# Block of two feed-forward layers, paged latent attention, convolution, final norm

A Trainium2 kernel in Tile, and a series of changes to it. Each change is traced through the code, then its result is given.

The kernel runs a feed-forward block, a mixer of latent attention (prompt and paged samples) and a depthwise convolution, a second feed-forward block and a final norm. Python generators with a modelled clock decide the order in which instructions are written. Products with the streamed weights use three float32r matmuls on high and low parts, and later feed-forward units use seven half-size products over combinations that `Combos` and `seven` form. Weights stream through `wr`, `wh` and `wl` with three buffers each, long-lived tiles share the tags in `slots`, and `MF` and `bank` rotate through eight PSUM banks. Tile orders readers and writers and reuses a slot after the last accessor of its tile.

## The inputs

The reference program's inputs, by name, type and shape:

~~~text
x_prompt: float32 [1, 512, 1024]
x_sample: float32 [8, 4, 1024]
cache_kv_latent: float32 [1, 320, 128, 256]
cache_k_rope: float32 [1, 320, 128, 32]
state_conv: float32 [1, 8, 30, 512]
page_table: int32 [8, 32]
meta_tokens: float32 [16, 1024]
ffn1_norm: float32 [1, 1024]
ffn1_w_gate: float32 [1, 1024, 2816]
ffn1_w_up: float32 [1, 1024, 2816]
ffn1_w_down: float32 [1, 2816, 1024]
mix_norm: float32 [1, 1024]
w_in: float32 [1, 1024, 1568]
q_norm: float32 [1, 256]
w_uq: float32 [1, 256, 768]
kv_norm: float32 [1, 256]
w_uk: float32 [1, 256, 8, 64]
w_uv: float32 [1, 256, 8, 64]
conv_w: float32 [1, 31, 512]
conv_b: float32 [1, 512]
conv_ln_g: float32 [1, 512]
conv_ln_b: float32 [1, 512]
attn_grp_norm: float32 [1, 512]
conv_grp_norm: float32 [1, 512]
w_out: float32 [1, 1024, 1024]
ffn2_norm: float32 [1, 1024]
ffn2_w_gate: float32 [1, 1024, 2816]
ffn2_w_up: float32 [1, 1024, 2816]
ffn2_w_down: float32 [1, 2816, 1024]
final_norm: float32 [1024]
~~~

## The kernel

This version passes the check below. Parts that the changes do not touch are left out, as marked.

~~~python
from contextlib import ExitStack
import concourse.bass as bass
import concourse.tile as tile
from concourse import mybir
from concourse._compat import with_exitstack
F32 = mybir.dt.float32
F32R = mybir.dt.float32r
I32 = mybir.dt.int32
AF = mybir.ActivationFunctionType
ALU = mybir.AluOpType
AX = mybir.AxisListType
D = 1024
KD = 8
FF = 2816
NF = 22
GROUPS = (8, 7, 7)
PLAIN1 = 5
PLAIN = 4
NP = 528
NS = 32
T = NP + NS
H2 = T // 2
HP2 = NP // 2
META = 16
NQ = T - META
HQ = NQ // 2
S0 = NQ - NS
H = 8
QT = 128
CW = 31
EPS = 1e-6
SCALE = 96.0 ** -0.5
NPOOL = 320
NEG = -1.0e30
PAD = CW - 1 - META
SEG = PAD + NP
GL = SEG + 8 * (CW - 1 + 4)
NORM0 = 12.5
NORM_LAT = 2.2
RS_LAT = 4.05
LAT_LAT = 1.5
SC_LAT = 4.41
PT_LAT = 0.82
US_LAT = 4.96
UP_LAT = 0.5
CS_LAT = 1.73
CN_LAT = 8.16
AN_LAT = 3.71
TAP_PACE = 0.75
PAGE_TIME = 6.62
AHEAD = 3
NEW_AT = 9
WORKERS = 2
PAGE_LAT = 2.04
WEIGHT_TIME = 0.0
LAST_W = 30
STEPS = "q0k1plr23ue4567"
PLAN = [c for c in STEPS if c not in "pe"]
QS_LAT = 1.23
QN_LAT = 2.12
QL_LAT = 0.96
QB_LAT = 1.7
QSPLIT = 10
BANKS = dict(mm=4, sa=2, nr=2)
BANK_OF = dict(mm="mm", nr="nr", sa="sa", pr="mm")
ENDS = [0, 0, 0, 1, 0, 0, 0, 0, 1, 1, 1, 1, 1, 1, 1, 1]
C_ID = 0
C_MASK = C_ID + 128
C_SMASK = C_MASK + 128
C_END = C_SMASK + 64
P_F1 = 0
P_MIX = 8
P_Q = 16
P_KV = 18
P_AG = 20
P_CG = 24
P_F2 = 28
P_FIN = 36
P_CB = 44
P_LG = 48
P_LB = 52
P_CWT = 56
P_END = P_CWT + 4 * CW
def v2(ap):
    return ap.rearrange("p (a b) -> p a b", a=2)
# ... lines 86 to 115 left out
):
    nc = tc.nc
    PS = bass.MemoryType.PSUM
    const = ctx.enter_context(tc.tile_pool(name="const", bufs=1))
    arena = ctx.enter_context(tc.tile_pool(name="arena", bufs=8))
    tmp = ctx.enter_context(tc.tile_pool(name="tmp", bufs=8))
    wpool = ctx.enter_context(tc.tile_pool(name="wpool", bufs=3))
    small = ctx.enter_context(tc.tile_pool(name="small", bufs=2))
    dram = ctx.enter_context(tc.tile_pool(name="dram", bufs=1, space=bass.MemoryType.DRAM))
    ps_s = ctx.enter_context(tc.tile_pool(name="ps_s", bufs=1, space=PS))
    slots = {"hq": 4, "x": 8, "y": 8, "z": 5, "w": 4, "g": 4}
    def U(tag, shape, dt=F32, name="u"):
        return arena.tile(shape, dt, tag=tag, bufs=slots[tag], name=name)
    def Tm(shape=None, name="t"):
        return tmp.tile(shape or [128, T], F32, tag="t", bufs=10, name=name)
    def MM(name="mm", who="mm"):
        return [SS([128, 512], name, who) for _ in range(2)]
    turn = [t for t in BANKS for _ in range(BANKS[t])]
    def MF():
        out = []
        for _ in range(2):
            turn.append(turn.pop(0))
            out.append(ps_s.tile([128, 512], F32, tag=turn[-1], bufs=BANKS[turn[-1]], name="mm"))
        return out
    def halves(fn, dst, ps, *srcs, r=slice(0, 128), n=HQ):
        for a in range(2):
            c = slice(a * n, a * n + n)
            last = fn(dst[:, c], ps[a][r, 0:n], *(x[:, c] for x in srcs))
        return last.ins
    def SS(shape, name="ss", who="mm"):
        return ps_s.tile(shape, F32, tag=BANK_OF[who], bufs=BANKS[BANK_OF[who]], name=name)
    def v_mul(o, i, x):
        return nc.vector.tensor_tensor(out=o, in0=i, in1=x, op=ALU.mult)
    def s_copy(o, i):
        return nc.scalar.activation(out=o, in_=i, func=AF.Copy)
    def S1(name, n=1, who=""):
        return small.tile([128, n], F32, tag=f"s{n}{who if n == 1 else ''}", bufs={1: {"": 2, "a": 12}.get(who, 8), NS: 2, 256: 4}[n], name=name)
    cst = const.tile([128, C_END], F32, name="cst")
    par = const.tile([128, P_END], F32, name="par")
    ones_c = const.tile([128, 128], F32, name="ones_c")
    unit = const.tile([128, 128], F32R, name="unit")
    lowm = const.tile([128, 1], F32, name="lowm")
    hlb = const.tile([128, 4], F32, name="hlb")
    epsb = const.tile([128, 1], F32, name="epsb")
    pg_sb = const.tile([8, 32], I32, name="pg_sb")
    pr_sb = const.tile([128, 64], I32, name="pr_sb")
    ln_sb = const.tile([128, 1], I32, name="ln_sb")
    ident = cst[:, C_ID:C_ID + 128]
    def col(c):
        return par[:, c:c + 1]
    stream = []
    def add_w(ap, n):
        stream.append((ap, n))
    def add_ffn(gu, dn, apart=0, plain=NF):
        f0 = 0
        for nf in GROUPS:
            for f in range(f0, f0 + nf):
                add_w(gu[f], 2048 if f < plain else 0)
            for d in range(KD - (apart if f0 + nf == NF else 0)):
                add_w(dn[d, :, 128 * f0:128 * (f0 + nf)], 128 * nf)
            f0 += nf
    add_ffn(f1_gu, f1_d, 0, PLAIN1)
    for c in PLAN:
        for ap, n in {"q": [(w_in_t[0], 1024), (w_in_t[1], 1024)],
                      "k": [(w_in_t[2], 1024)], "l": [(w_in_t[3], 1024)], "r": [(w_r_t, 512)],
                      "u": [(w_uq_t[0], 1024), (w_uq_t[1], 1024)]}.get(c) or [(w_in_t[4 + int(c, 16)], 1024)]:
            add_w(ap, n)
    add_w(w_uk_t, 1024)
    add_w(w_uv_t, 1024)
    for d, e in [(d, 1) for d in range(KD)] + [(d, 0) for d in range(KD)]:
        add_w(w_out_t[d, :, 512 * e:512 * e + 512], 512)
    add_ffn(f2_gu, f2_d, 2, PLAIN)
    subs = []
    for i, (ap, n) in enumerate(stream):
        for c0 in range(0, n, 512):
            subs.append((i, c0, min(512, n - c0)))
# ... lines 192 to 199 left out
    def w_dma(upto):
        while st["dma"] < min(upto, len(subs)):
# ... lines 202 to 211 left out
            t = wpool.tile([128, n], F32, tag="wr", bufs=3, name="wr")
# ... lines 213 to 216 left out
    def w_split(upto):
        while st["split"] < min(upto, len(subs)):
# ... lines 219 to 221 left out
            if n == 0:
                splits[j] = seven(*subs[j][0:2])
                st["split"] += 1
                w_dma(j + 8)
                continue
            raw = raws.pop(j)
            hi = wpool.tile([128, n], F32R, tag="wh", bufs=3, name="wh")
            lo = wpool.tile([128, n], F32R, tag="wl", bufs=3, name="wl")
            nc.scalar.activation(out=hi, in_=raw, func=AF.Copy)
            nc.gpsimd.tensor_tensor(out=lo, in0=raw, in1=hi.bitcast(F32), op=ALU.subtract)
            splits[j] = (hi, lo)
            st["split"] += 1
            w_dma(j + 4)
    def seven(i, m):
        a = raws[i, "a"]
        (a11, a21), (a12, a22) = [[t[:, j] for j in range(2)] for t in a]
        w = {0: a11, 4: a11, 5: a12, 6: a22}[m] if m in (0, 4, 5, 6) else raws[i, "s"]
        hi = wpool.tile([128, 512], F32R, tag="wh", bufs=3, name="wh")
        lo = wpool.tile([128, 512], F32R, tag="wl", bufs=3, name="wl")
        nc.scalar.activation(out=hi, in_=w, func=AF.Copy)
        nc.vector.tensor_tensor(out=lo, in0=w, in1=hi.bitcast(F32), op=ALU.subtract)
        if m == 0:
            raws[i, "s"] = U("x", [128, 512], F32, "ws")
        if m < 4:
            t = raws[i, "s"]
            out, x, y, op = [(t, a21, a22, ALU.add), (t, t, a11, ALU.subtract), (t, a12, t, ALU.subtract),
                             (a11, a11, a21, ALU.subtract)][m]
            nc.vector.tensor_tensor(out=out, in0=x, in1=y, op=op)
        if m == 3:
            raws.pop((i, "s"))
        if m == 6:
            raws.pop((i, "a"))
        return hi, lo
    class Weights:
        def __init__(self):
            self.i = st["use"]
            self.j = first_sub[self.i]
            st["use"] += 1
        def at(self, c, n=128):
            j = self.j + c // 512
            c %= 512
            w_split(j + 1)
            hi, lo = splits[j]
            return hi[:, c:c + n], lo[:, c:c + n]
        def product(self, m):
            w_split(self.j + m + 1)
            return splits[self.j + m]
        def spent(self, m):
            splits.pop(self.j + m)
            w_split(self.j + m + 4)
        def done(self, c):
            j = self.j + c // 512
            splits.pop(j)
            w_split(j + 4)
    def mm3(ps, wh, wl, xh, xl, n, first, last, m=128):
        for o, pairs in ((0, ((wh, xh), (wh, xl))), (1, ((wl, xh),))):
            for j, (w, x) in enumerate(pairs):
# ... lines 279 to 286 left out
    class Ev:
        def __init__(self):
            self.at = None
            self.val = None
        def set(self, val=None, after=0.0):
            self.at = clock[0] + after
            self.val = val
        @property
        def ready(self):
            return self.at is not None and self.at <= clock[0]
    class Sleep:
        def __init__(self, us):
            self.us = us
# ... lines 300 to 303 left out
    def spawn(gen, prio):
        serial[0] += 1
        procs.append([prio, serial[0], clock[0], None, gen])
    def run():
        while procs:
# ... lines 309 to 321 left out
            if not ready:
                assert nxt is not None, "processes wait for each other"
                clock[0] = nxt
                continue
# ... lines 326 to 341 left out
    def rsqrt(ssums, oi, q, t0=0, site=0, scale=1.0, times=1.0):
# ... lines 343 to 350 left out
        r = tmp.tile([128, 3, q], F32, tag="r", bufs=1, name="r")
# ... lines 352 to 357 left out
        rr = tmp.tile([128, q], F32R, tag="rr", bufs=1, name="rr")
        last_rsqrt[0] = nc.vector.scalar_tensor_tensor(out=rr, in0=r1, scalar=lowm[:, 0:1], in1=r0, op0=ALU.mult, op1=ALU.add)
        return rr
    def newton3(p1, r0, r1, rx, scale=1.0, times=1.0):
        x = rx
        i = r1.bitcast(I32)
        nc.vector.tensor_scalar(out=x, in0=p1, scalar1=scale, scalar2=EPS, op0=ALU.mult, op1=ALU.add)
        nc.vector.tensor_scalar(out=i, in0=x.bitcast(I32), scalar1=1, scalar2=None, op0=ALU.logical_shift_right)
        nc.vector.tensor_scalar(out=r0.bitcast(I32), in0=i, scalar1=-1.0, scalar2=1597463007.0, op0=ALU.mult, op1=ALU.add)
        for n in range(3):
            f = times if n == 2 else 1.0
            nc.vector.tensor_tensor(out=r1, in0=x, in1=r0, op=ALU.mult)
            nc.vector.scalar_tensor_tensor(out=r1, in0=r1, scalar=-0.5 * f, in1=r0, op0=ALU.mult, op1=ALU.mult)
            nc.vector.scalar_tensor_tensor(out=r0, in0=r1, scalar=1.5 * f, in1=r0, op0=ALU.add, op1=ALU.mult)
    def newton(p1, r0, r1, scale=1.0):
        nc.scalar.activation(out=r0, in_=p1, func=AF.Sqrt, scale=scale, bias=epsb[:, 0:1])
        nc.vector.reciprocal(out=r0, in_=r0)
        nc.vector.scalar_tensor_tensor(out=r1, in0=p1, scalar=EPS / scale, in1=r0, op0=ALU.add, op1=ALU.mult)
        nc.vector.scalar_tensor_tensor(out=r1, in0=r1, scalar=-0.5 * scale, in1=r0, op0=ALU.mult, op1=ALU.mult)
        nc.vector.scalar_tensor_tensor(out=r0, in0=r1, scalar=1.5, in1=r0, op0=ALU.add, op1=ALU.mult)
    def warm(n):
        ps = SS([128, 128], "warm")
        for _ in range(n):
            nc.tensor.matmul(out=ps, lhsT=ones_c, rhs=ones_c, start=True, stop=True)
    def spread(rb, r0):
        q = r0.shape[-1]
        for j in range(4):
            r = slice(32 * j, 32 * j + 2)
            p2 = SS([128, q], "p2", "nr")
            nc.tensor.matmul(out=p2, lhsT=unit[r], rhs=r0[r], start=True, stop=True, tile_position=(32 * j, 0))
            if j % 2 == 0:
                nc.scalar.activation(out=rb[:, q * j:q * j + q], in_=p2, func=AF.Copy)
            else:
                nc.vector.tensor_copy(out=rb[:, q * j:q * j + q], in_=p2)
    def rsqrt_proc(get_ssum, oi, ev, n=NQ, site=0, scale=1.0, times=1.0):
        q = n // 4
        r0 = rsqrt(get_ssum(), oi, q, 0, site, scale, times)
        yield 0.3
        yield Sleep(RS_LAT)
        rb = tmp.tile([128, n], F32, tag="rb", bufs=2, name="rb")
        spread(rb, r0)
        yield 0.95
        ev.set(rb)
    def rsqrt_after(us, get_ssum, oi, n, site):
        ev = Ev()
        def norm():
            yield Sleep(us)
            yield from rsqrt_proc(get_ssum, oi, ev, n, site)
        spawn(norm(), 0)
        return ev
    def square(part, after=None, pool=False):
        sq = Tm([128, part.shape[-1]], "sq")
        if pool:
            ins = nc.gpsimd.tensor_tensor(out=sq, in0=part, in1=part, op=ALU.mult)
        else:
            ins = nc.scalar.activation(out=sq, in_=part, func=AF.Square)
        if after is not None:
            tc.add_manual_dep(ins.ins, after.ins.name, mybir.DependencyInfo(
                mybir.DependencyClass.NoSync, mybir.DependencyReason.DATA), reason="the products wait for less")
        return sq
    def accumulate(s, part, after=None, pool=False):
        sq = square(part, after, pool)
        if s is not None:
            nc.vector.tensor_tensor(out=sq, in0=s, in1=sq, op=ALU.add)
        return sq
    hs = [None] * 4
    def hk(k):
        return hs[k // 2][:, k % 2]
    class Split:
        def __init__(self, gain, n):
            self.g = gain
            self.n = n
            self.x = [None] * KD
            self.ssum = None
            self.ev = None
# ... lines 433 to 442 left out
        def square(self, k, after=None, pool=False):
            self.ssum = accumulate(self.ssum, hk(k), after, pool)
            if k == KD - 1 and self.g != P_FIN:
                self.ev = rsqrt_after(NORM0 if self.g == P_F1 else NORM_LAT, lambda: [self.ssum], 0, self.n, {P_F1: 0, P_MIX: 1, P_F2: 7}[self.g])
    class Evict:
        def __init__(self, ev, most=2):
            self.ev = ev
            self.most = most
            self.q = []
        def add(self, fn):
            self.q.append(fn)
            self.flush()
        def flush(self):
            if self.ev.ready:
                for fn in self.q:
                    fn()
                self.q = []
        def room(self):
            self.flush()
            if len(self.q) >= self.most:
                yield self.ev
                self.flush()
        def drain(self):
            if self.q:
                yield self.ev
                self.flush()
    anchors = []
    def late(inst):
        tc.add_manual_dep(inst.ins, (anchors.pop(0) if len(anchors) > 1 else anchors[0]).name, mybir.DependencyInfo(
            mybir.DependencyClass.Sync, mybir.DependencyReason.DATA), reason="not before the mixers come near")
        return inst
    class Combos:
        def __init__(self, xs):
            self.xs = xs
            self.n = xs.n // 2
            self.tag = "w" if xs.n == T else "hq"
            self.at = {}
            self.sums = [{} for _ in range(4)]
        def split(self, k, names, src, tag):
            t = U(tag, [128, 2, src.shape[-1]], F32R, "xc")
            nc.scalar.activation(out=t[:, 0], in_=src, func=AF.Copy)
            nc.vector.tensor_tensor(out=t[:, 1], in0=src, in1=t[:, 0].bitcast(F32), op=ALU.subtract)
            for i, name in enumerate(names):
                c = slice(i * self.n, i * self.n + self.n)
                self.at[name, k] = t[:, 0, c], t[:, 1, c]
        def steps(self):
            n = self.n
            for k in range(4):
                x, sums = {}, self.sums[k]
                def norm(i, k=k, x=x):
                    x[i] = Tm([128, 2 * n], "xn")
                    nc.vector.scalar_tensor_tensor(out=x[i], in0=hk(k + 4 * i), scalar=col(self.xs.g + k + 4 * i),
                                                   in1=self.xs.ev.val, op0=ALU.mult, op1=ALU.mult)
                def add(i, j, a, b, op=ALU.subtract, x=x, sums=sums):
                    if i not in sums:
                        sums[i] = Tm([128, 2, n], "xt")
                    nc.vector.tensor_tensor(out=sums[i][:, j], in0=a(), in1=b(), op=op)
                def b(i, j, x=x):
                    return lambda: x[i][:, j * n:j * n + n]
                def t(i, j, sums=sums):
                    return lambda: sums[i][:, j]
                yield lambda: norm(0)
                yield lambda: self.split(k, ["b11"], x[0][:, 0:n], "g")
                yield lambda: norm(1)
                yield lambda: (add(0, 0, b(0, 1), b(0, 0)), add(0, 1, b(1, 1), t(0, 0)))
                yield lambda: self.split(k, ["t1", "t2"], sums[0].rearrange("p a b -> p (a b)"), "z" if k < 2 else self.tag)
                yield lambda: (add(1, 0, b(1, 1), b(0, 1)), add(1, 1, b(1, 0), t(0, 1)))
                yield lambda: (self.split(k, ["b21", "b22"], x[1], "z" if k < 2 else self.tag), x.clear(), sums.pop(0))
                if k == 0:
                    yield lambda: self.last(0, "z")
        def last(self, k, tag="x"):
            self.split(k, ["t3", "t4"], self.sums[k].pop(1).rearrange("p a b -> p (a b)"), tag)
    def seven_unit(w, cb, n, hid, late):
        def bank():
            turn.append(turn.pop(0))
            return ps_s.tile([128, n], F32, tag=turn[-1], bufs=BANKS[turn[-1]], name="mm")
        def mm(m, ps, name, first):
            wh, wl = w.product(m)
            for k in range(4):
                xh, xl = cb.at[name, k]
                c = slice(128 * k, 128 * k + 128)
                for j, (w_, x) in enumerate(((wh, xh), (wh, xl), (wl, xh))):
                    nc.tensor.matmul(out=ps, lhsT=w_[:, c], rhs=x, start=first and k == 0 and j == 0, stop=k == 3 and j == 2,
                                     skip_group_check=True)
                yield 0.376
            w.spent(m)
            if late:
                cb.last(late.pop(0))
        def snap(src):
            s = Tm([128, n], "sn")
            nc.scalar.activation(out=s, in_=src, func=AF.Copy)
            return s
        def add(out, a, b):
            nc.vector.tensor_tensor(out=out, in0=a, in1=b, op=ALU.add)
        b1, b2, b3 = bank(), bank(), bank()
        g = Tm([128, 2 * n], "gu")
        yield from mm(0, b1, "b11", True)
        s1 = snap(b1)
        yield from mm(1, b2, "t1", True)
        s5 = snap(b2)
        yield from mm(2, b1, "t2", False)
        u2 = snap(b1)
        yield from mm(3, b2, "b22", False)
        add(g[:, n:], b2, u2)
        u2 = None
        yield from mm(4, b1, "t3", False)
        add(b2, b1, s5)
        s5 = None
        yield from mm(5, b3, "b21", True)
        add(g[:, 0:n], b3, s1)
        s1 = b3 = None
        last_silu[0] = nc.scalar.activation(out=g, in_=g, func=AF.Silu)
        yield from mm(6, b1, "t4", False)
        hv = Tm([128, 2 * n], "hv")
        for a, ps in ((0, b1), (1, b2)):
            c = slice(a * n, a * n + n)
            nc.vector.tensor_tensor(out=hv[:, c], in0=g[:, c], in1=ps, op=ALU.mult)
        x = U("y", [128, 2, 2 * n], F32R, "hid")
        nc.scalar.activation(out=x[:, 0], in_=hv, func=AF.Copy)
        nc.vector.tensor_tensor(out=x[:, 1], in0=hv, in1=x[:, 0].bitcast(F32), op=ALU.subtract)
        hid.append(x)
    def ffn(xs, hook, tail=None, plain=NF):
        ev = Evict(xs.ev, 1)
        n = xs.n // 2
        cb = steps = None
        late = [1, 2, 3]
        f_all = 0
        for gi, nf in enumerate(GROUPS):
            hid = []
            for f in range(nf):
                f_all += 1
                if f_all > plain:
                    yield from ev.drain()
                    xs.x = None
                    yield from seven_unit(Weights(), cb, n, hid, late)
                    continue
                gu = []
                w = Weights()
                pair = [MF()]
                for kh in range(2):
                    for j in range(2):
                        if len(pair) == j:
                            yield from ev.room()
                            pair.append(MF())
                        for k in range(4 * kh, 4 * kh + 4):
                            mm3(pair[j], *w.at(1024 * kh + 512 * j + 128 * (k % 4)), xs.x[k][:, 0], xs.x[k][:, 1], n,
                                k == 0, k == KD - 1)
                            yield 0.715
                            ev.flush()
                            if plain < NF and xs.ev.ready:
                                if cb is None:
                                    cb = Combos(xs)
                                    steps = cb.steps()
                                if (step := next(steps, None)) is not None:
                                    step()
                        w.done(1024 * kh + 512 * j)
                    if f_all == plain:
                        for k in range(4 * kh, 4 * kh + 4):
                            xs.x[k] = None
                def evict(pair=pair, gu=gu):
                    for j in range(2):
                        t = Tm([128, 2 * n], "gu")
                        halves(v_mul, t, pair[j], xs.ev.val, n=n)
                        if j == 0:
                            last_silu[0] = nc.scalar.activation(out=t, in_=t, func=AF.Silu)
                        gu.append(t)
                    x = U("y", [128, 2, 2 * n], F32R, "hid")
                    hv = Tm([128, 2 * n], "hv")
                    nc.vector.tensor_tensor(out=hv, in0=gu[0], in1=gu[1], op=ALU.mult)
                    nc.scalar.activation(out=x[:, 0], in_=hv, func=AF.Copy)
                    nc.gpsimd.tensor_tensor(out=x[:, 1], in0=hv, in1=x[:, 0].bitcast(F32), op=ALU.subtract)
                    hid.append(x)
                ev.add(evict)
            yield from ev.drain()
            if gi == len(GROUPS) - 1:
                xs.x = cb = None
                table = nc.scalar.activation(out=S1("first"), in_=epsb, func=AF.Sqrt)
                tc.add_manual_dep(table.ins, last_silu[0].ins.name, mybir.DependencyInfo(
# ... lines 621 to 651 left out
    def latent_tile(src, ev, c, j, t0=0):
        yield from ev.room()
        ps = yield from proj(src, 128, t0)
        ev.add(lambda: halves(v_mul, c[:, j], ps, src.ev.val[:, t0:T], n=(T - t0) // 2))
        yield 0.715
# ... lines 657 to 678 left out
    def acc(ct):
        return acc2[ct // 2][:, ct % 2]
# ... lines 681 to 684 left out
        def evict():
            z = Tm(name="z")
            if j == 1:
                halves(v_mul, z, ps, src.ev.val, n=H2)
                nc.scalar.activation(out=z, in_=z, func=AF.Tanh, scale=0.5)
            else:
                halves(lambda o, i, x: nc.vector.scalar_tensor_tensor(out=o, in0=i, scalar=0.5, in1=x, op0=ALU.mult, op1=ALU.mult),
                       z, ps, src.ev.val, n=H2)
            zs.append(z)
# ... lines 694 to 713 left out
    def scaled(a, gain, r, out=None):
        out = a if out is None else out
        nc.vector.scalar_tensor_tensor(out=out, in0=a, scalar=col(gain), in1=r, op0=ALU.mult, op1=ALU.mult)
        return out
    def split(a, eng, tag):
        o = U(tag, [128, 2, NQ], F32R, "mix")
        nc.scalar.activation(out=o[:, 0], in_=a, func=AF.Copy)
        eng.tensor_tensor(out=o[:, 1], in0=a, in1=o[:, 0].bitcast(F32), op=ALU.subtract)
        return o[:, 0], o[:, 1]
    def conv_proc():
        last_tap = None
        for ct in range(4):
# ... lines 726 to 730 left out
            seg = g[:, SEG:GL].rearrange("p (b s) -> p b s", b=8)
            asm = a[:, S0:NQ].rearrange("p (b s) -> p b s", b=8)
            taps = par[:, P_CWT + ct * CW:P_CWT + (ct + 1) * CW]
            for b in range(0, 8, 4):
                x = seg[:, b:b + 4, 0:4]
                x = bass.AP(tensor=x.tensor, offset=x.offset, ap=[*x.ap, [1, CW]])
                t = Tm([128, 4, 4, CW], "win")
                nc.gpsimd.tensor_tensor(out=t, in0=x, in1=taps.unsqueeze(1).unsqueeze(1).to_broadcast([128, 4, 4, CW]),
                                        op=ALU.mult)
                nc.vector.tensor_reduce(out=asm[:, b:b + 4], in_=t, op=ALU.add, axis=AX.X)
                t = None
            nc.vector.tensor_scalar(out=a[:, S0:NQ], in0=a[:, S0:NQ], scalar1=col(P_CB + ct), scalar2=None, op0=ALU.add)
            for tp in range(CW):
                w = col(P_CWT + ct * CW + tp)
                if tp == 0:
                    first_tap = nc.vector.tensor_scalar(out=a[:, 0:S0], in0=g[:, 0:S0], scalar1=w, scalar2=col(P_CB + ct),
                                                        op0=ALU.mult, op1=ALU.add)
                    if last_tap is not None:
                        tc.add_manual_dep(first_tap.ins, last_tap.ins.name, mybir.DependencyInfo(
                            mybir.DependencyClass.NoSync, mybir.DependencyReason.DATA), reason="one channel block at a time")
                else:
                    last_tap = nc.vector.scalar_tensor_tensor(out=a[:, 0:S0], in0=g[:, tp:S0 + tp], scalar=w, in1=a[:, 0:S0],
                                                   op0=ALU.mult, op1=ALU.add)
                yield Sleep(TAP_PACE)
            glu[ct] = None
            conv_sum(ct)
        spawn(conv_tail(), 0)
    def conv_sum(ct):
        if ct == 1:
            csum[0] = U("g", [128, NQ], F32, "cs")
            nc.gpsimd.tensor_tensor(out=csum[0], in0=acc(0), in1=acc(1), op=ALU.add)
        elif ct > 1:
            nc.gpsimd.tensor_tensor(out=csum[0], in0=csum[0], in1=acc(ct), op=ALU.add)
    def conv_tail():
        yield Sleep(CS_LAT)
        for a_ in range(2):
            mu = SS([128, HQ], "mu", "nr")
            nc.tensor.matmul(out=mu, lhsT=ones_c, rhs=csum[0][:, a_ * HQ:a_ * HQ + HQ], start=True, stop=True)
            for ct in range(4):
                a = acc(ct)[:, a_ * HQ:a_ * HQ + HQ]
                nc.vector.tensor_tensor(out=a, in0=a, in1=mu, op=ALU.subtract)
            yield 0.48
            yield Sleep(1.5)
        csum[0] = None
        s = [square(acc(ct)) for ct in range(4)]
        yield Sleep(CN_LAT)
        ev = Ev()
        yield from rsqrt_proc(lambda: s, 2, ev, site=4)
        s = []
        yield Sleep(1.0)
        for ct in range(4):
            a = acc(ct)
            nc.vector.scalar_tensor_tensor(out=a, in0=a, scalar=col(P_LG + ct), in1=ev.val, op0=ALU.mult, op1=ALU.mult)
            t = Tm([128, NQ], "th")
            nc.scalar.activation(out=t, in_=a, func=AF.Tanh, scale=0.5, bias=hlb[:, ct:ct + 1])
            nc.vector.tensor_scalar(out=a, in0=a, scalar1=col(P_LB + ct), scalar2=None, op0=ALU.add)
            nc.vector.scalar_tensor_tensor(out=a, in0=t, scalar=1.0, in1=a, op0=ALU.add, op1=ALU.mult)
            s.append(square(a))
            yield Sleep(0.8)
        yield Sleep(CN_LAT)
        ev = Ev()
        yield from rsqrt_proc(lambda: s, 2, ev, site=5, scale=0.25, times=0.5)
        s = None
        yield Sleep(1.0)
        for ct in range(4):
            t = scaled(acc(ct), P_CG + ct, ev.val, Tm([128, NQ], "cg"))
            if ct % 2 == 1:
                acc2[ct // 2] = None
            conv_out[ct] = split(t, nc.gpsimd, "x" if ct == 2 else "z")
            yield Sleep(0.8)
        conv_done.set(None, 2.0)
    qlat = const.tile([128, 2, 2, 128], F32, name="qlat")
    qbd = const.tile([128, 2, 128], F32, name="qbd")
    kr = const.tile([64, T], F32, name="kr")
# ... lines 805 to 807 left out
    ccs = const.tile([128, 2, NS], F32, name="ccs")
    ot = [None, None]
    o_acc = [const.tile([128, 256], F32, name=f"o_acc{g}") for g in range(2)]
# ... lines 811 to 813 left out
    NCHUNK = 16
    last_page = [None]
    def load_chunk(i, after=None):
# ... lines 817 to 819 left out
        rope = small.tile([128, 2, 128], F32, tag="rope", bufs=AHEAD + 1, name="rope")
        tiles = [U("w" if i % 3 == 0 and i <= LAST_W else "y", [128, 2, 512], F32, "page") for _ in range(4)]
        for pg in range(2):
# ... lines 823 to 834 left out
            for b in range(4):
                last_page[0] = nc.sync.dma_start(out=tiles[b][:, pg], in_=pool_c[bass.ds(vals[b], 1)].rearrange("o p c -> p (o c)")).ins
                if after is not None and pg == 0:
                    tc.add_manual_dep(last_page[0], after.name, mybir.DependencyInfo(mybir.DependencyClass.Sync, mybir.DependencyReason.DATA), reason="slots")
# ... lines 839 to 871 left out
    def chunk_pt(p):
        pt = SS([128, 2, 128], "pt", "sa")
        for pg in range(2):
            nc.tensor.transpose(out=pt[:, pg], in_=p[:, 128 * pg:128 * pg + 128], identity=ident)
        pts = S1("pts", 256)
        nc.scalar.activation(out=pts, in_=pt.rearrange("p a b -> p (a b)"), func=AF.Copy)
        return pts
# ... lines 879 to 891 left out
    def add_o(g, ob, al):
        if al is None:
            nc.vector.tensor_copy(out=o_acc[g], in_=ob)
        else:
            nc.vector.scalar_tensor_tensor(out=o_acc[g], in0=o_acc[g], scalar=al[:, 0:1], in1=ob, op0=ALU.mult, op1=ALU.add)
# ... lines 897 to 991 left out
    def keys(j):
        return (0, META) if j == 0 else (META + QT * (j - 1), QT)
    def v_of(j, hd):
        r = slice(32 * (hd % 2), 32 * (hd % 2) + META) if j == 0 else slice(0, QT)
        c = 64 * (hd // 2) if j == 0 else 64 * hd
        return vt[j // 2][r, j % 2, c:c + 64]
    def prompt_kv(ch, cl):
# ... lines 999 to 1013 left out
        for j in range(5):
# ... lines 1015 to 1024 left out
            if j > 0:
                nc.scalar.activation(out=vt[j // 2][:, j % 2], in_=ps, func=AF.Copy)
            else:
                for o in range(2):
                    nc.scalar.activation(
                        out=vt[0][32 * o:32 * o + n, 0, 0:256].rearrange("p (h c) -> p h c", c=64),
                        in_=ps[0:n].rearrange("p (h o c) -> p o h c", o=2, c=64)[:, o], func=AF.Copy)
            yield 1.3
        w.done(0)
        w.done(512)
    def unit_scores(i, qp, p, t):
        nk = META + QT * (t + 1)
        out = []
        rl = small.tile([QT, 2, 64], F32, tag=f"dgl{i}", bufs=1, name="rl")
        for o in range(2):
            rows = 96 if o == 0 else 128
            parts = [(0, nk)] if nk <= 512 else [(0, HP2), (HP2, nk)]
            ss = []
            for k0, k1 in parts:
                ps = SS([128, 512], "s", "pr")[:, 0:k1 - k0]
                nc.tensor.matmul(out=ps, lhsT=qp[p][0:rows, o, QT * t:QT * t + QT], rhs=kp[p][0:rows, o, k0:k1], start=True, stop=True)
                ss.append(ps)
            k0 = nk - QT - parts[-1][0]
            dg = ss[-1][:, k0:k0 + QT]
            nc.vector.tensor_tensor(out=dg, in0=dg, in1=cst[:, C_MASK:C_MASK + QT], op=ALU.add)
            pr = Tm([QT, NP], "pr")
            mx = None
            for (k0, k1), ps in zip(parts, ss):
                m_ = S1("mx", 1, "p%d" % i)
                nc.vector.tensor_scalar(out=pr[:, k0:k1], in0=ps, scalar1=-SCALE,
                                        scalar2=-NEG if mx is None else mx[:, 0:1], op0=ALU.mult, op1=ALU.min,
                                        accum_out=m_)
                mx = m_
            ls = []
            for (k0, k1), ps in zip(parts, ss):
                ls.append(S1("l", 1, "p%d" % i))
                nc.scalar.activation(out=pr[:, k0:k1], in_=ps, func=AF.Exp, scale=SCALE, bias=mx[:, 0:1], accum_out=ls[-1])
            l = ls[0]
            if len(ls) > 1:
                nc.vector.tensor_tensor(out=l, in0=l, in1=ls[1], op=ALU.add)
            nc.vector.reciprocal(out=l, in_=l)
            nc.gpsimd.tensor_copy(out=rl[:, o], in_=l.to_broadcast([QT, 64]))
            out.append(pr)
        return out, rl
    def unit_pt(i, t, prs, rl):
        out = []
        ps = SS([128, 2, QT], "pt0", "pr")
# ... lines 1072 to 1090 left out
        return pt0s, out, rlt
    def unit_pv(p, t, ptss, rl):
        if at[p // 2] is None:
            at[p // 2] = U("z", [128, 2, NQ], F32, "at")
# ... lines 1095 to 1100 left out
        nc.vector.tensor_tensor(out=at[p // 2][:, p % 2, QT * t:QT * t + QT], in0=ps, in1=rl, op=ALU.mult)
    def prompt_worker(i, qp, units, done):
        while units:
            p, t = units.pop(0)
# ... lines 1105 to 1115 left out
    hscr = dram.tile([128, KD, NQ], F32, name="hscr")
    def main():
# ... lines 1118 to 1129 left out
        mix = Split(P_MIX, T)
        def feed_mix(d):
            if d == 0:
                late(nc.sync.dma_start(out=cst, in_=consts))
                late(nc.sync.dma_start(out=pg_sb, in_=pages))
                late(nc.sync.dma_start(out=pr_sb, in_=pages_rep))
                late(nc.sync.dma_start(out=ln_sb, in_=lane))
            if d == 1:
                nc.vector.tensor_scalar(out=pr_sb, in0=pr_sb, scalar1=32, scalar2=ln_sb[:, 0:1], op0=ALU.mult, op1=ALU.add)
            if d == 2:
                load_chunk(0)
            mix.feed(d)
            nc.sync.dma_start(out=hscr[:, d, :], in_=hk(d)[:, META:T])
            if d % 2 == 1:
                hs[d // 2] = None
        yield from ffn(xs, feed_mix, None, PLAIN1)
        ev = Evict(mix.ev)
        cosT, sinT = U("g", [128, T], F32, "cosT"), U("g", [128, T], F32, "sinT")
        late(nc.sync.dma_start(out=cosT, in_=rope_t[:, 0]))
        late(nc.sync.dma_start(out=sinT, in_=rope_t[:, 1]))
        wukT = [U("g", [128, 2, 256], F32, "wukT") for _ in range(2)]
        for i in range(2):
            late(nc.sync.dma_start(out=wukT[i], in_=w_ukT[:, 2 * i:2 * i + 2]))
        uqw = [Tm([128, 512], "uqw") for _ in range(4)]
        for i in range(4):
            late(nc.sync.dma_start(out=uqw[i], in_=w_uq_t[i // 2, :, 512 * (i % 2):512 * (i % 2) + 512]))
        nc.gpsimd.memset(qbd, 0.0)
        q_ev, c_ev, new_ev, s_done = Ev(), Ev(), Ev(), Ev()
        lat = {}
        def queries():
            qc = lat["q"] = U("z", [128, 2, NQ], F32, "qc")
            for j in range(2):
                yield from latent_tile(mix, ev, qc, j, META)
            yield from ev.drain()
            spawn(sample_latent(qc[:, :, S0:NQ]), 0)
            for i in range(1, AHEAD):
                load_chunk(i)
# ... lines 1167 to 1219 left out
        def latents(j):
            if j == 0:
                lat["c"] = U("z", [128, 2, T], F32, "cc")
            yield from latent_tile(mix, ev, lat["c"], j)
        def prompt_latent():
            yield from ev.drain()
            spawn(latent_finish(lat.pop("q")[:, :, 0:S0], P_Q, q_ev), 0)
# ... lines 1227 to 1247 left out
            def uq(w, c0):
                ps = MM()
                for k in range(2):
                    mm3(ps, *w.at(512 * k + c0), qh[:, k], ql[:, k], n, k == 0, k == 1)
                return ps
# ... lines 1253 to 1277 left out
        def latents_end():
            yield from ev.drain()
            spawn(latent_finish(lat["c"], P_KV, c_ev), 0)
            spawn(latents_out(), 0)
# ... lines 1282 to 1327 left out
        def out_half(parts):
            ps = MM()
            w = Weights()
            for i in range(4):
                mm3(ps, *w.at(128 * i), *parts[i], HQ, i == 0, i == 3)
                if i == 3:
                    w.done(0)
                yield 0.715
            halves(lambda o, i, x: nc.vector.tensor_tensor(out=o, in0=i, in1=x, op=ALU.add), hk(d), ps, hk(d))
# ... lines 1337 to 1345 left out
        for d in range(KD):
            yield from out_half(mix_a)
            f2.feed(d)
        for i in range(4):
            conv_out[i] = None
        mix_a.clear()
        qp.clear()
        cosT = sinT = None
        fin = Split(P_FIN, NQ)
        class Tail:
            def load(self, n):
                raw = [U("x", [128, n], F32, "er") for _ in range(2)]
                out = []
                for i in range(2):
                    nc.sync.dma_start(out=raw[i], in_=f2_d[KD - 2 + i, :, 128 * NF - n:])
                for i in range(2):
                    hi, lo = U("x", [128, n], F32R, "eh"), U("x", [128, n], F32R, "el")
                    nc.scalar.activation(out=hi, in_=raw[i], func=AF.Copy)
                    nc.gpsimd.tensor_tensor(out=lo, in0=raw[i], in1=hi.bitcast(F32), op=ALU.subtract)
                    out.append((hi, lo))
                return out
            def run(self, ends, hid):
                hg = Tm([128, 2, HQ], "hg"), U("x", [128, 3, HQ], F32, "hg")
                for a in range(2):
                    for k in range(2):
# ... lines 1371 to 1394 left out
            def norm(self, a, ps, hg):
                c = slice(a * HQ, a * HQ + HQ)
                r0 = rsqrt([fin.ssum[:, c]] + self.sq[2 * a:2 * a + 2], 0, HQ // 4)
                yield
                rb = Tm([128, HQ], "rb")
                spread(rb, r0)
                y = Tm([128, 2, HQ], "y")
                nc.gpsimd.tensor_tensor(out=y, in0=hg[:, 0:2], in1=rb.unsqueeze(1).to_broadcast([128, 2, HQ]), op=ALU.mult)
                nc.scalar.dma_start(out=y_t[:, 0:2, c], in_=y)
                yield
                for k in range(2, KD):
                    if k % 2 == 0:
                        y = Tm([128, 2, HQ], "y")
                    if k == 6 and a == 1:
                        nc.gpsimd.tensor_tensor(out=y[:, 0], in0=hg[:, 2], in1=rb, op=ALU.mult)
                        yield
                        continue
                    ins = nc.vector.scalar_tensor_tensor(out=y[:, k % 2], in0=hk(k)[:, c], scalar=col(P_FIN + k), in1=rb,
                                                         op0=ALU.mult, op1=ALU.mult)
                    if a == 0 and k >= 4:
                        tc.add_manual_dep(ins.ins, last_rsqrt[0].ins.name, mybir.DependencyInfo(
                            mybir.DependencyClass.NoSync, mybir.DependencyReason.DATA), reason="the last norm comes first")
                    if k % 2 == 1:
                        nc.sync.dma_start(out=y_t[:, k - 1:k + 1, c], in_=y)
                    yield
# ... lines 1420 to 1433 left out
_OUT_SHAPES = [(128, KD, NQ), (128, 2, T), (32, T), (128, 4, CW - 1), (128, 4, 8, CW - 1)]
def _constants():
# ... lines 1436 to 1440 left out
    pos = np.concatenate([np.arange(NP), np.tile(4096 + np.arange(4), 8)]).astype(np.float32)
    ang = (pos[None, :] * inv[:, None]).astype(np.float32)
    cos, sin = np.cos(ang), np.sin(ang)
    rot = np.stack([np.tile(np.concatenate([cos, cos]), (4, 1)), np.tile(np.concatenate([-sin, sin]), (4, 1))], axis=1)
# ... lines 1445 to 1455 left out
    def rows(w, n):
        return w.reshape(n, 128, -1).transpose(1, 0, 2)
    def vec(v):
        return v.reshape(-1, 128).T
# ... lines 1460 to 1503 left out
_INS = ["x_t", "consts", "rope_t", "params", "f1_gu", "f1_d", "f2_gu", "f2_d", "w_in_t", "w_r_t", "w_uq_t", "w_uk_t", "w_ukT",
        "w_uv_t", "w_out_t", "pool_c", "pool_r", "state_t", "pages", "pages_rep", "lane"]
def kernel(**inputs):
# ... lines 1507 to 1512 left out
    for name in _INS:
        arrays[f"in_{name}"] = laid[name]
        args.append(nc.dram_tensor(f"in_{name}", laid[name].shape, mybir.dt.from_np(laid[name].dtype), kind="ExternalInput").ap())
    for i, shape in enumerate(_OUT_SHAPES):
        args.append(nc.dram_tensor(f"out_{i}", shape, F32, kind="ExternalOutput").ap())
# ... lines 1518 to 1531 left out
~~~

## The check

Each version is built for the chip and then run in the instruction-level simulator with its race detector on. The run must end, and the outputs must be finite and agree with the reference within bounds. A version can fail by a data race (a PSUM bank conflict among them), a semaphore race, a deadlock, NaN or inf, wrong values, a read of memory that it has not written, or a refusal by the build. The simulator fills memory that was never written with NaN and refuses most reads of bytes that still belong to an earlier tile. Tile gives a tile its slot at its first write; tiles of one tag take their slots in the order in which the code first writes them, while other ready work may be reordered; a deadlock over slots is found when the kernel is built.

## Change 1, to the kernel above

~~~diff
--- before.py
+++ after.py
@@ -14,8 +14,7 @@
 FF = 2816
 NF = 22
 GROUPS = (8, 7, 7)
-PLAIN1 = 5
-PLAIN = 4
+PLAIN = 3
 NP = 528
 NS = 32
 T = NP + NS
@@ -174,7 +173,7 @@
             for d in range(KD - (apart if f0 + nf == NF else 0)):
                 add_w(dn[d, :, 128 * f0:128 * (f0 + nf)], 128 * nf)
             f0 += nf
-    add_ffn(f1_gu, f1_d, 0, PLAIN1)
+    add_ffn(f1_gu, f1_d)
     for c in PLAN:
         for ap, n in {"q": [(w_in_t[0], 1024), (w_in_t[1], 1024)],
                       "k": [(w_in_t[2], 1024)], "l": [(w_in_t[3], 1024)], "r": [(w_r_t, 512)],
@@ -235,22 +234,24 @@
     def seven(i, m):
         a = raws[i, "a"]
         (a11, a21), (a12, a22) = [[t[:, j] for j in range(2)] for t in a]
-        w = {0: a11, 4: a11, 5: a12, 6: a22}[m] if m in (0, 4, 5, 6) else raws[i, "s"]
+        if m == 1:
+            raws[i, "s"] = U("x", [128, 512], F32, "ws")
+        if m in (1, 2, 3):
+            w = raws[i, "s"]
+            x, y, op = {1: (a21, a22, ALU.add), 2: (w, a11, ALU.subtract), 3: (a12, w, ALU.subtract)}[m]
+            nc.vector.tensor_tensor(out=w, in0=x, in1=y, op=op)
+        elif m == 4:
+            raws.pop((i, "s"))
+            w = a11
+            nc.vector.tensor_tensor(out=w, in0=a11, in1=a21, op=ALU.subtract)
+        else:
+            w = {0: a11, 5: a12, 6: a22}[m]
+        if m == 6:
+            raws.pop((i, "a"))
         hi = wpool.tile([128, 512], F32R, tag="wh", bufs=3, name="wh")
         lo = wpool.tile([128, 512], F32R, tag="wl", bufs=3, name="wl")
         nc.scalar.activation(out=hi, in_=w, func=AF.Copy)
         nc.vector.tensor_tensor(out=lo, in0=w, in1=hi.bitcast(F32), op=ALU.subtract)
-        if m == 0:
-            raws[i, "s"] = U("x", [128, 512], F32, "ws")
-        if m < 4:
-            t = raws[i, "s"]
-            out, x, y, op = [(t, a21, a22, ALU.add), (t, t, a11, ALU.subtract), (t, a12, t, ALU.subtract),
-                             (a11, a11, a21, ALU.subtract)][m]
-            nc.vector.tensor_tensor(out=out, in0=x, in1=y, op=op)
-        if m == 3:
-            raws.pop((i, "s"))
-        if m == 6:
-            raws.pop((i, "a"))
         return hi, lo
     class Weights:
         def __init__(self):
@@ -475,7 +476,6 @@
         def __init__(self, xs):
             self.xs = xs
             self.n = xs.n // 2
-            self.tag = "w" if xs.n == T else "hq"
             self.at = {}
             self.sums = [{} for _ in range(4)]
         def split(self, k, names, src, tag):
@@ -505,14 +505,14 @@
                 yield lambda: self.split(k, ["b11"], x[0][:, 0:n], "g")
                 yield lambda: norm(1)
                 yield lambda: (add(0, 0, b(0, 1), b(0, 0)), add(0, 1, b(1, 1), t(0, 0)))
-                yield lambda: self.split(k, ["t1", "t2"], sums[0].rearrange("p a b -> p (a b)"), "z" if k < 2 else self.tag)
+                yield lambda: self.split(k, ["t1", "t2"], sums[0].rearrange("p a b -> p (a b)"), "z" if k < 2 else "hq")
                 yield lambda: (add(1, 0, b(1, 1), b(0, 1)), add(1, 1, b(1, 0), t(0, 1)))
-                yield lambda: (self.split(k, ["b21", "b22"], x[1], "z" if k < 2 else self.tag), x.clear(), sums.pop(0))
+                yield lambda: (self.split(k, ["b21", "b22"], x[1], "z" if k < 2 else "hq"), x.clear(), sums.pop(0))
                 if k == 0:
                     yield lambda: self.last(0, "z")
         def last(self, k, tag="x"):
             self.split(k, ["t3", "t4"], self.sums[k].pop(1).rearrange("p a b -> p (a b)"), tag)
-    def seven_unit(w, cb, n, hid, late):
+    def seven_unit(w, cb, n, hid):
         def bank():
             turn.append(turn.pop(0))
             return ps_s.tile([128, n], F32, tag=turn[-1], bufs=BANKS[turn[-1]], name="mm")
@@ -526,8 +526,6 @@
                                      skip_group_check=True)
                 yield 0.376
             w.spent(m)
-            if late:
-                cb.last(late.pop(0))
         def snap(src):
             s = Tm([128, n], "sn")
             nc.scalar.activation(out=s, in_=src, func=AF.Copy)
@@ -574,7 +572,9 @@
                 if f_all > plain:
                     yield from ev.drain()
                     xs.x = None
-                    yield from seven_unit(Weights(), cb, n, hid, late)
+                    while late:
+                        cb.last(late.pop(0))
+                    yield from seven_unit(Weights(), cb, n, hid)
                     continue
                 gu = []
                 w = Weights()
@@ -593,8 +593,11 @@
                                 if cb is None:
                                     cb = Combos(xs)
                                     steps = cb.steps()
-                                if (step := next(steps, None)) is not None:
-                                    step()
+                                for _ in range(1 + k % 2):
+                                    if (step := next(steps, None)) is not None:
+                                        step()
+                                    elif f_all == plain and kh == 1 and late:
+                                        cb.last(late.pop(0))
                         w.done(1024 * kh + 512 * j)
                     if f_all == plain:
                         for k in range(4 * kh, 4 * kh + 4):
@@ -1035,7 +1038,7 @@
     def unit_scores(i, qp, p, t):
         nk = META + QT * (t + 1)
         out = []
-        rl = small.tile([QT, 2, 64], F32, tag=f"dgl{i}", bufs=1, name="rl")
+        rl = small.tile([QT, 2, 64], F32, tag=f"dgl{i}", bufs=2, name="rl")
         for o in range(2):
             rows = 96 if o == 0 else 128
             parts = [(0, nk)] if nk <= 512 else [(0, HP2), (HP2, nk)]
@@ -1142,7 +1145,7 @@
             nc.sync.dma_start(out=hscr[:, d, :], in_=hk(d)[:, META:T])
             if d % 2 == 1:
                 hs[d // 2] = None
-        yield from ffn(xs, feed_mix, None, PLAIN1)
+        yield from ffn(xs, feed_mix)
         ev = Evict(mix.ev)
         cosT, sinT = U("g", [128, T], F32, "cosT"), U("g", [128, T], F32, "sinT")
         late(nc.sync.dma_start(out=cosT, in_=rope_t[:, 0]))
~~~

The change makes the first `ffn` wholly plain, starts the second's seven-product units after three plain ones, forms each weight combination in `seven` just before its split, and gives `dgl{i}` two buffers. Two things are to be checked: whether every `cb.at` entry is written before `seven_unit` reads it, and whether `"ws"` and the `"t3"`/`"t4"` splits find free `"x"` slots in first-write order.

`Combos.steps` yields seven steps for each of four `k` and one more for `k == 0`, 29 in all. In unit two `ev.room()` stands before the second `MF`, so `xs.ev` is ready for at least 12 of its `mm3` calls. `range(1 + k % 2)` gives six steps per four calls: 18 there and 12 in the first half of unit three. In the second half `k` of 4 and 5 pop the three `late` entries, and `while late` stands before `seven_unit`. Every name is in `cb.at` first.

`"x"` has eight slots. Count against it the eight `xs.x` tiles and the weight pairs in `raws[i, "a"]`. After the `xs.x` tiles the code asks for the first pair, then the second through `w_dma(j + 8)` at product 0, then three `"t3"`/`"t4"` splits, then `"ws"` at `m == 1`: 2 + 2 + 3 + 1 = 8. Unit three's matmuls, on pieces queued earlier, free four `xs.x` tiles per half. Later, a pair last read by product 6 and a `"ws"` last read by product 3 make room for the next three tiles.

Verdict: it passes the check.

Result: the version passed the check.

## Change 2, to the kernel above

This one passes the check and is taken as given; a later change starts from it.

~~~diff
--- before.py
+++ after.py
@@ -35,7 +35,7 @@
 PAD = CW - 1 - META
 SEG = PAD + NP
 GL = SEG + 8 * (CW - 1 + 4)
-NORM0 = 12.5
+NORM0 = 15.5
 NORM_LAT = 2.2
 RS_LAT = 4.05
 LAT_LAT = 1.5
@@ -46,10 +46,11 @@
 CS_LAT = 1.73
 CN_LAT = 8.16
 AN_LAT = 3.71
-TAP_PACE = 0.75
+TAP_PACE = 1.05
+CN_WAIT = 8.0
 PAGE_TIME = 6.62
 AHEAD = 3
-NEW_AT = 9
+NEW_AT = 12
 WORKERS = 2
 PAGE_LAT = 2.04
 WEIGHT_TIME = 0.0
@@ -61,8 +62,8 @@
 QL_LAT = 0.96
 QB_LAT = 1.7
 QSPLIT = 10
-BANKS = dict(mm=4, sa=2, nr=2)
-BANK_OF = dict(mm="mm", nr="nr", sa="sa", pr="mm")
+BANKS = dict(mm=4, sa=2, nr=1, cv=1)
+BANK_OF = dict(mm="mm", nr="nr", sa="sa", pr="mm", cv="cv")
 ENDS = [0, 0, 0, 1, 0, 0, 0, 0, 1, 1, 1, 1, 1, 1, 1, 1]
 C_ID = 0
 C_MASK = C_ID + 128
@@ -155,6 +156,7 @@
     ones_c = const.tile([128, 128], F32, name="ones_c")
     unit = const.tile([128, 128], F32R, name="unit")
     lowm = const.tile([128, 1], F32, name="lowm")
+    quad = const.tile([128, 4], F32, name="quad")
     hlb = const.tile([128, 4], F32, name="hlb")
     epsb = const.tile([128, 1], F32, name="epsb")
     pg_sb = const.tile([8, 32], I32, name="pg_sb")
~~~

## Change 3, to the kernel above

~~~diff
--- before.py
+++ after.py
@@ -1035,7 +1035,7 @@
     def unit_scores(i, qp, p, t):
         nk = META + QT * (t + 1)
         out = []
-        rl = small.tile([QT, 2, 64], F32, tag=f"dgl{i}", bufs=1, name="rl")
+        rl = small.tile([QT, 2, 64], F32, tag=f"dgl{i}", bufs=2, name="rl")
         for o in range(2):
             rows = 96 if o == 0 else 128
             parts = [(0, nk)] if nk <= 512 else [(0, HP2), (HP2, nk)]
@@ -1142,7 +1142,7 @@
             nc.sync.dma_start(out=hscr[:, d, :], in_=hk(d)[:, META:T])
             if d % 2 == 1:
                 hs[d // 2] = None
-        yield from ffn(xs, feed_mix, None, PLAIN1)
+        yield from ffn(xs, feed_mix)
         ev = Evict(mix.ev)
         cosT, sinT = U("g", [128, T], F32, "cosT"), U("g", [128, T], F32, "sinT")
         late(nc.sync.dma_start(out=cosT, in_=rope_t[:, 0]))
~~~

The change gives `dgl{i}` two buffers and calls the first `ffn` without `PLAIN1`, so that its `plain` defaults to `NF`. Two things are to be checked: whether the second buffer of `rl` fits in SBUF and keeps each unit's values until read, and whether the pieces `add_ffn` queues for `f1_gu` are those that `Weights.at` and `done` expect in every unit.

`rl` is `[QT, 2, 64]` in F32, 512 bytes per partition, so the second buffer adds 512 bytes for each of `WORKERS = 2` tags. Each call of `unit_scores` writes its own tile, and a slot passes on only after the old tile's readers, so the values last.

`add_ffn(f1_gu, f1_d, 0, PLAIN1)` still queues plain pieces only for `f < 5`. From unit six the stream holds products, which `seven` cuts from the pair `raws[i, "a"]`. `ffn` now has `plain` = 22, so it treats unit six as plain and reads `xs.x` up to unit 22, where `f_all == plain`. Those eight tiles, taken in lines left out, fill the eight `"x"` slots throughout.

Unit six's pair, taken in lines left out, also needs `"x"` slots. It waits for `xs.x`, whose last readers are unit 22's matmuls. Their `wh` tiles come in first-write order behind unit six's, and unit six's splits read the pair. The circle is closed. `Weights.at` would also take products 0 to 3 for plain pieces, but wrong values need a run, and the build stops first.

Verdict: it deadlocks.

Result: the version deadlocked.

~~~text
DeadlockException: Deadlock detected!
Tile qp_6606 (needed by I-6607, InstMemset from kernel.py::1242) is waiting for a slot of tag 'hq' of pool 'arena' (bufs=4); all of that tag's slots are held by h_117, h_124, h_129, h_132.
Tile ra_727 (needed by I-728, InstDMACopy from kernel.py::208) is waiting for a slot of tag 'x' of pool 'arena' (bufs=8); all of that tag's slots are held by xs_147, xs_150, xs_153, xs_156, xs_159, xs_162, xs_165, xs_168.
Tile wr_1238 (needed by I-1239, InstDMACopy from kernel.py::213) is waiting for a slot of tag 'wr' (without tag= or offset=, a tile's tag is its name) of pool 'wpool' (bufs=3); all of that tag's slots are held by wr_1193, wr_1224, wr_1231.
If the tiles on a line above must be live at the same time, raise bufs= for their tag or give some of them another tag.
[cut]
~~~

## Change 4, on top of change 1

~~~diff
--- before.py
+++ after.py
@@ -234,24 +234,22 @@
     def seven(i, m):
         a = raws[i, "a"]
         (a11, a21), (a12, a22) = [[t[:, j] for j in range(2)] for t in a]
-        if m == 1:
-            raws[i, "s"] = U("x", [128, 512], F32, "ws")
-        if m in (1, 2, 3):
-            w = raws[i, "s"]
-            x, y, op = {1: (a21, a22, ALU.add), 2: (w, a11, ALU.subtract), 3: (a12, w, ALU.subtract)}[m]
-            nc.vector.tensor_tensor(out=w, in0=x, in1=y, op=op)
-        elif m == 4:
-            raws.pop((i, "s"))
-            w = a11
-            nc.vector.tensor_tensor(out=w, in0=a11, in1=a21, op=ALU.subtract)
-        else:
-            w = {0: a11, 5: a12, 6: a22}[m]
-        if m == 6:
-            raws.pop((i, "a"))
+        w = {0: a11, 4: a11, 5: a12, 6: a22}[m] if m in (0, 4, 5, 6) else raws[i, "s"]
         hi = wpool.tile([128, 512], F32R, tag="wh", bufs=3, name="wh")
         lo = wpool.tile([128, 512], F32R, tag="wl", bufs=3, name="wl")
         nc.scalar.activation(out=hi, in_=w, func=AF.Copy)
         nc.vector.tensor_tensor(out=lo, in0=w, in1=hi.bitcast(F32), op=ALU.subtract)
+        if m == 0:
+            raws[i, "s"] = U("x", [128, 512], F32, "ws")
+        if m < 4:
+            t = raws[i, "s"]
+            out, x, y, op = [(t, a21, a22, ALU.add), (t, t, a11, ALU.subtract), (t, a12, t, ALU.subtract),
+                             (a11, a11, a21, ALU.subtract)][m]
+            nc.vector.tensor_tensor(out=out, in0=x, in1=y, op=op)
+        if m == 3:
+            raws.pop((i, "s"))
+        if m == 6:
+            raws.pop((i, "a"))
         return hi, lo
     class Weights:
         def __init__(self):
@@ -476,6 +474,7 @@
         def __init__(self, xs):
             self.xs = xs
             self.n = xs.n // 2
+            self.tag = "w" if xs.n == T else "hq"
             self.at = {}
             self.sums = [{} for _ in range(4)]
         def split(self, k, names, src, tag):
~~~

The change makes `seven` split the current operand first and then form the next product's combination, and sets `self.tag` in `Combos`. Two things are to be checked: whether each in-place update of `raws[i, "s"]` and `a11` follows the last read of the old value and yields the next product's operand, and whether `"ws"`, now first written at `m == 0`, finds a free `"x"` slot.

At `m == 0` the split reads `a11`, then `t` becomes `a21 + a22`, the operand of product 1. After that split `t` becomes `t - a11`, then after product 2's split `a12 - t`. At `m == 3` the split reads `t`, and then `a11` becomes `a11 - a21` for product 4. Before that update the old `a11` was last read by the one at `m == 1`. Each update is written behind the `activation` and the subtraction that read the old value, and Tile makes the overwrite wait for both. The operands equal those of the version it starts from. `self.tag` is set, while both splits name `"hq"`.

`"x"` has eight slots. Count the eight `xs.x` tiles and both weight pairs against it. Behind `xs.x` come the first pair, `"ws"`, the second pair through `w_dma(j + 8)`, and three `late` splits: 2 + 1 + 2 + 3 = 8. Unit three's plain matmuls release four `xs.x` tiles per half and need none of these. The next unit's `"ws"` follows the old one's last read at `m == 3`, and the pair after next follows product 6's split.

Verdict: it passes the check.

Result: the version passed the check.

## Change 5, to the kernel above

~~~diff
--- before.py
+++ after.py
@@ -505,9 +505,9 @@
                 yield lambda: self.split(k, ["b11"], x[0][:, 0:n], "g")
                 yield lambda: norm(1)
                 yield lambda: (add(0, 0, b(0, 1), b(0, 0)), add(0, 1, b(1, 1), t(0, 0)))
-                yield lambda: self.split(k, ["t1", "t2"], sums[0].rearrange("p a b -> p (a b)"), "z" if k < 2 else self.tag)
+                yield lambda: self.split(k, ["t1", "t2"], sums[0].rearrange("p a b -> p (a b)"), "z" if k < 2 else "hq")
                 yield lambda: (add(1, 0, b(1, 1), b(0, 1)), add(1, 1, b(1, 0), t(0, 1)))
-                yield lambda: (self.split(k, ["b21", "b22"], x[1], "z" if k < 2 else self.tag), x.clear(), sums.pop(0))
+                yield lambda: (self.split(k, ["b21", "b22"], x[1], "z" if k < 2 else "hq"), x.clear(), sums.pop(0))
                 if k == 0:
                     yield lambda: self.last(0, "z")
         def last(self, k, tag="x"):
~~~

The change puts the `Combos` splits for `k` of 2 and 3 in tag `"hq"` in both feed-forward blocks, where the first block used `"w"`. Two things are to be checked: whether four `"hq"` slots are free in the first `ffn` when these splits are first written, and whether the first-write order within `"hq"` leaves no tile waiting on one whose readers come later.

`slots` gives `"hq"` four slots, and `hs` keeps the residual in four tiles of two channel blocks, which, by lines left out, occupy them in the first block. For `k` of 2 and 3 the splits `["t1", "t2"]` and `["b21", "b22"]` now ask for four more. `norm` reads `hk(k + 4 * i)` for them, but it is not the last reader. `feed_mix` hands `hk(d)` to `mix.feed(d)` and stores it in `hscr`, and only after an odd `d` does `hs[d // 2] = None` follow. `feed_mix` takes the block's finished outputs, which need the hidden tiles of all 22 units.

In first-write order the split at `k == 2` stands behind the four `hs` tiles. Unit six, the first past `PLAIN1 = 5`, can run product 0, since `"b11"` lies in `"g"`. Product 1 reads `cb.at["t1", 2]`. That split waits for an `hs` tile, the `hs` tile for `feed_mix`, `feed_mix` for unit six, and unit six for the split. Products 1, 2 and 3 keep the three `wh` buffers, so product 4's split and the loads behind it stop as well.

Verdict: it deadlocks.

Result: the version deadlocked.

~~~text
DeadlockException: Deadlock detected!
Tile xc_608 (needed by I-609, InstActivation from kernel.py::483) is waiting for a slot of tag 'hq' of pool 'arena' (bufs=4); all of that tag's slots are held by h_117, h_124, h_129, h_132.
Tile wr_1300 (needed by I-1301, InstDMACopy from kernel.py::213) is waiting for a slot of tag 'wr' (without tag= or offset=, a tile's tag is its name) of pool 'wpool' (bufs=3); all of that tag's slots are held by wr_1230, wr_1250, wr_1271.
Tile wh_1024 (needed by I-1026, InstActivation from kernel.py::241) is waiting for a slot of tag 'wh' (without tag= or offset=, a tile's tag is its name) of pool 'wpool' (bufs=3); all of that tag's slots are held by wh_1002, wh_940, wh_969.
[cut]
~~~

## Change 6, on top of change 2

~~~diff
--- before.py
+++ after.py
@@ -156,7 +156,6 @@
     ones_c = const.tile([128, 128], F32, name="ones_c")
     unit = const.tile([128, 128], F32R, name="unit")
     lowm = const.tile([128, 1], F32, name="lowm")
-    quad = const.tile([128, 4], F32, name="quad")
     hlb = const.tile([128, 4], F32, name="hlb")
     epsb = const.tile([128, 1], F32, name="epsb")
     pg_sb = const.tile([8, 32], I32, name="pg_sb")
@@ -165,13 +164,25 @@
     ident = cst[:, C_ID:C_ID + 128]
     def col(c):
         return par[:, c:c + 1]
+    def behind(ins, *others):
+        for o in others:
+            if o is not None:
+                tc.add_manual_dep(ins.ins, o.ins.name, mybir.DependencyInfo(
+                    mybir.DependencyClass.NoSync, mybir.DependencyReason.DATA), reason="the order in which the products need them")
+        return ins
     stream = []
+    first_new = set()
+    prepared = set()
     def add_w(ap, n):
         stream.append((ap, n))
-    def add_ffn(gu, dn, apart=0, plain=NF):
+    def add_ffn(gu, dn, apart=0, plain=NF, skip=0):
         f0 = 0
         for nf in GROUPS:
             for f in range(f0, f0 + nf):
+                if f == plain:
+                    first_new.add(len(stream))
+                if skip <= f < plain < NF:
+                    prepared.add(len(stream))
                 add_w(gu[f], 2048 if f < plain else 0)
             for d in range(KD - (apart if f0 + nf == NF else 0)):
                 add_w(dn[d, :, 128 * f0:128 * (f0 + nf)], 128 * nf)
@@ -381,11 +392,11 @@
         ps = SS([128, 128], "warm")
         for _ in range(n):
             nc.tensor.matmul(out=ps, lhsT=ones_c, rhs=ones_c, start=True, stop=True)
-    def spread(rb, r0):
+    def spread(rb, r0, site=0):
         q = r0.shape[-1]
         for j in range(4):
             r = slice(32 * j, 32 * j + 2)
-            p2 = SS([128, q], "p2", "nr")
+            p2 = SS([128, q], "p2", "nr" if site in (2, 3) or j % 2 else "cv")
             nc.tensor.matmul(out=p2, lhsT=unit[r], rhs=r0[r], start=True, stop=True, tile_position=(32 * j, 0))
             if j % 2 == 0:
                 nc.scalar.activation(out=rb[:, q * j:q * j + q], in_=p2, func=AF.Copy)
@@ -397,7 +408,7 @@
         yield 0.3
         yield Sleep(RS_LAT)
         rb = tmp.tile([128, n], F32, tag="rb", bufs=2, name="rb")
-        spread(rb, r0)
+        spread(rb, r0, site)
         yield 0.95
         ev.set(rb)
     def rsqrt_after(us, get_ssum, oi, n, site):
@@ -742,18 +753,21 @@
                 nc.vector.tensor_reduce(out=asm[:, b:b + 4], in_=t, op=ALU.add, axis=AX.X)
                 t = None
             nc.vector.tensor_scalar(out=a[:, S0:NQ], in0=a[:, S0:NQ], scalar1=col(P_CB + ct), scalar2=None, op0=ALU.add)
+            ps = SS([128, S0], "cacc", "cv")
             for tp in range(CW):
                 w = col(P_CWT + ct * CW + tp)
                 if tp == 0:
-                    first_tap = nc.vector.tensor_scalar(out=a[:, 0:S0], in0=g[:, 0:S0], scalar1=w, scalar2=col(P_CB + ct),
+                    first_tap = nc.vector.tensor_scalar(out=ps, in0=g[:, 0:S0], scalar1=w, scalar2=col(P_CB + ct),
                                                         op0=ALU.mult, op1=ALU.add)
                     if last_tap is not None:
                         tc.add_manual_dep(first_tap.ins, last_tap.ins.name, mybir.DependencyInfo(
                             mybir.DependencyClass.NoSync, mybir.DependencyReason.DATA), reason="one channel block at a time")
                 else:
-                    last_tap = nc.vector.scalar_tensor_tensor(out=a[:, 0:S0], in0=g[:, tp:S0 + tp], scalar=w, in1=a[:, 0:S0],
+                    last_tap = nc.vector.scalar_tensor_tensor(out=ps, in0=g[:, tp:S0 + tp], scalar=w, in1=ps,
                                                    op0=ALU.mult, op1=ALU.add)
                 yield Sleep(TAP_PACE)
+            nc.scalar.activation(out=a[:, 0:S0], in_=ps, func=AF.Copy)
+            ps = None
             glu[ct] = None
             conv_sum(ct)
         spawn(conv_tail(), 0)
@@ -766,7 +780,7 @@
     def conv_tail():
         yield Sleep(CS_LAT)
         for a_ in range(2):
-            mu = SS([128, HQ], "mu", "nr")
+            mu = SS([128, HQ], "mu", ("nr", "cv")[a_])
             nc.tensor.matmul(out=mu, lhsT=ones_c, rhs=csum[0][:, a_ * HQ:a_ * HQ + HQ], start=True, stop=True)
             for ct in range(4):
                 a = acc(ct)[:, a_ * HQ:a_ * HQ + HQ]
~~~

The change accumulates the convolution taps in a PSUM tile `cacc`, moves one `mu` and some `p2` tiles to `"cv"`, removes `quad`, and adds weight-stream bookkeeping. Two things are to be checked: whether `spread` can obtain the single `"cv"` slot at each site while `MF` tiles await that norm, and whether `cacc` keeps its slot from first tap to copy without blocking another `"cv"` user.

`turn` is four `"mm"`, two `"sa"`, `"nr"`, `"cv"`. In the first block six draws take `"mm"` and `"sa"` before `ev.room()` waits, so `spread` finds `"cv"` free. That block's units draw 5 * 4 + 17 * 3 = 71 times, remainder 7 of 8. Its 24 output blocks, at equal draws each, keep the remainder, and `uq` and `out_half` use `MM`, which does not turn the list. If the left-out `proj` keeps it too, the second block's first `MF` draws `"cv"` and `"mm"`.

Its norm has site 7, so `p2` at `j == 0` asks for `"cv"`, after unit one's matmuls have written there. The `MF` tile is read only by `evict`, which multiplies by `xs.ev.val`. That value is `rb`, whose first quarter is copied from `p2`. `p2` waits for the single `"cv"` slot, the slot for `evict`, `evict` for `rb`, and `rb` for `p2`. Later units fill `"mm"` and the weight buffers and stop.

`cacc` is 512 F32 values, one bank. Each block's copy ends its use, and `conv_tail` is spawned after the fourth, so that place closes no circle.

Verdict: it deadlocks.

Result: the version deadlocked.

~~~text
DeadlockException: Deadlock detected!
Tile ra_11035 (needed by I-11036, InstDMACopy from kernel.py::221) is waiting for a slot of tag 'x' of pool 'arena' (bufs=8); all of that tag's slots are held by xs_10280, xs_10319, xs_10359, xs_10399, xs_10439, xs_10479, xs_10519, xs_10559.
Tile p2_10662 (needed by I-10663, InstMatmult from kernel.py::400) is waiting for a slot of tag 'cv' of pool 'ps_s' (bufs=1); all of that tag's slots are held by mm_10565.
Tile mm_10925 (needed by I-10927, InstMatmult from kernel.py::293) is waiting for a slot of tag 'mm' (without tag= or offset=, a tile's tag is its name) of pool 'ps_s' (bufs=4); all of that tag's slots are held by mm_10566, mm_10597, mm_10598, mm_10744.
[cut]
~~~

## Change 7, on top of change 1

~~~diff
--- before.py
+++ after.py
@@ -593,11 +593,8 @@
                                 if cb is None:
                                     cb = Combos(xs)
                                     steps = cb.steps()
-                                for _ in range(1 + k % 2):
-                                    if (step := next(steps, None)) is not None:
-                                        step()
-                                    elif f_all == plain and kh == 1 and late:
-                                        cb.last(late.pop(0))
+                                if (step := next(steps, None)) is not None:
+                                    step()
                         w.done(1024 * kh + 512 * j)
                     if f_all == plain:
                         for k in range(4 * kh, 4 * kh + 4):
@@ -1352,8 +1349,6 @@
         for i in range(4):
             conv_out[i] = None
         mix_a.clear()
-        qp.clear()
-        cosT = sinT = None
         fin = Split(P_FIN, NQ)
         class Tail:
             def load(self, n):
~~~

The change runs one `Combos` step per `mm3`, leaves every `late` split to the loop before `seven_unit`, and drops `qp.clear()` and `cosT = sinT = None`. Two things are to be checked: whether all steps finish within the `PLAIN` units, before `seven_unit` reads `cb.at`, and whether the slots of `cosT`, `sinT` and `qp` are released before the second `ffn` needs them.

`Combos.steps` has 4 * 7 + 1 = 29 steps. The second block's norm takes `NORM_LAT` 2.2, then 0.3, `RS_LAT` 4.05 and 0.95, or 7.5 us. If the left-out part of `run` serves priority 0 first, its two sleeps can each overrun by one `mm3` of 0.715, giving 8.93 us. Unit one alone has 16 `mm3` calls, 11.44 us, so `xs.ev` is set within it. Units two and three then offer 32 calls at one step each, enough for 29. By then every `add(1, ...)` has run, so `while late` finds `self.sums[k]` for `k` of 1, 2 and 3 and writes the last splits before `seven_unit` reads `cb.at`. In `"x"` they now stand behind both pairs and `"ws"`, and 2 + 2 + 1 + 3 is still 8.

`cosT` and `sinT` lie in `"g"`, where the block needs four slots for `"b11"`, and the splits for `k` of 2 and 3 need four in `"hq"`. The version it starts from emptied `qp` and both names at this point, so no later line there could read them, and the later lines are unchanged. Tile builds a release from a tile's accessors, not from Python names. Each slot thus passes on after the same last read as before.

Verdict: it passes the check.

Result: the version passed the check.
